# A change to a kernel

A Trainium2 kernel in raw Bass. Each change is traced through the code before it is run; then its result is given, and at the end why.

## The inputs

From the reference program:

~~~python
D_MODEL = 1024
BATCH = 1
SEQ = 512
DEPTH = 2
GRID_W = 64
CTX_LEN = 256
HEAD_DIM = 64
NA_HEADS = 6
NA_DIM = NA_HEADS * HEAD_DIM
NA_ROWS = 8
NA_COLS = 16
NA_QBLOCK = 16
NA_KSPAN = 32
HG_HEADS = 6
HG_DK = 64
HG_DV = 64
HG_DIM = HG_HEADS * HG_DV
HG_CHUNK = 64
CONV_DIM = 256
CONV_WIDTH = 3
MIX_DIM = NA_DIM + HG_DIM + CONV_DIM
N_EXPERTS = 16
EXPERT_DIM = 512
EC_CAPACITY_FACTOR = 2
ROPE_BASE = 10000.0
NORM_EPS = 1e-6
N_MOD = 6
N_A_LAYERS = DEPTH // 2
N_B_LAYERS = DEPTH - N_A_LAYERS
A_HEADS = D_MODEL // (2 * HEAD_DIM)
A_VDIM = 2 * HEAD_DIM
A_QK_WIDTH = A_HEADS * 2 * HEAD_DIM
A_V_WIDTH = A_HEADS * A_VDIM
B_HEADS = D_MODEL // HEAD_DIM
B_WIDTH = B_HEADS * HEAD_DIM
FFN_HIDDEN = 256 * ((8 * D_MODEL // 3 + 255) // 256)
BLOCK_Q = 128
NUM_BUCKETS = 32
MAX_DISTANCE = 128
N_MOD_2 = 9
EPS = 1e-6
_drawn_inputs = setup_inputs
def setup_inputs(seed=0):
    out = dict(first_inputs(seed))
    for name, value in second_inputs(seed + 1).items():
        if name != "x":
            out[name + "_2"] = value
    return out
def setup_inputs(seed=0):
    import zlib
    import numpy as np
    out = dict(_drawn_inputs(seed))
    spreads = {}
    factors = {'na_q_norm': 8.0,
     'na_k_norm': 8.0,
     'na_rpb': 6.395,
     'hg_norm': 3.269,
     'norm_g_2': 7.381,
     'a_lambda_2': 37.638,
     'a_subln_g_2': 25.517,
     'kv_ada_b_2': 7.976,
     'kv_norm_g_2': 8.0,
     'final_g_2': 8.079}
    for name, (base, spread) in spreads.items():
        noise = np.random.default_rng([zlib.crc32(name.encode()), seed]).standard_normal(out[name].shape)
        drawn = base * np.exp(spread * noise) if base else spread * noise
        out[name] = jnp.asarray(drawn.astype(out[name].dtype))
    for name, factor in factors.items():
        out[name] = (out[name] * factor).astype(out[name].dtype)
    return out
~~~

## The kernel

This version passes the check below. Parts that the changes do not touch are left out, as marked.

~~~python
from contextlib import ExitStack
import numpy as np
import concourse.bass as bass
from concourse import mybir
F32 = mybir.dt.float32
I32 = mybir.dt.int32
U32 = mybir.dt.uint32
F32R = mybir.dt.float32r
ALU = mybir.AluOpType
ACT = mybir.ActivationFunctionType
AX = mybir.AxisListType.X
P = 128
D = 1024
KT = D // P
NLAT, NCTX = 512, 256
# ... lines 16 to 20 left out
GRID_W, NA_ROWS, NA_COLS = 64, 8, 16
# ... lines 22 to 27 left out
N_EXP, EXP_DIM = 16, 512
CAP_LAT, CAP_CTX = 2 * NLAT // N_EXP, 2 * NCTX // N_EXP
N_MOD1, N_MOD2 = 6, 9
FFN = 2816
FT = FFN // P
# ... lines 33 to 37 left out
SLOTS = 8
TILE = KT * P
# ... lines 40 to 95 left out
def bias_tables(rpb):
# ... lines 97 to 99 left out
    for j, tiles in ((0, (3, 0)), (1, (0, 1)), (3, (2, 3))):
        qc = BLOCK * j + p % BLOCK
        first = np.clip(qc - NA_COLS // 2, 0, GRID_W - NA_COLS)
        for tile in tiles:
            kr, kc = (k // BLOCK, key_cols[tile][k % BLOCK]) if tile < 3 else (k % 64 // 8, 56 * (k // 64) + k % 8)
            inside = (kc >= first) & (kc < first + NA_COLS)
# ... lines 106 to 135 left out
FIRST = {}
# ... lines 137 to 146 left out
        self.sem = ctx.enter_context(nc.semaphore(name))
        self.count = 0
    def reserve(self, n):
        base = self.count
        self.count += n
        return base
def build(nc, wtile, wahead, wmod, wshift, conds, params, consts, rope, onehot, biases, x_in, out, dbg=None, dbg_name="X", upto=99, limit=10 ** 9):
    with ExitStack() as ctx:
        def sb(name, n):
            return ctx.enter_context(nc.sbuf_tensor(name, [P, n], F32))
        at_byte = {}
        def sb_split(name, n):
            at_byte[name] = (-(-nc.sbuf_base // 32) * 32, n)
            return sb(name, n)
        X = sb_split("X", KT * NTOK)
        H = sb_split("H", 8192)
        ring = sb_split("ring", SLOTS * TILE)
        PB = sb_split("PB", 23552)
        par = sb("par", N_PARAM)
        con = sb("con", N_CONST)
        modc = sb("modc", 2 * 72 + 36)
# ... lines 168 to 180 stand in the diff
        rel_rows = nc.dram_tensor("rel_rows", (A_HEADS, P, REL_W), F32, kind="Internal").ap()
        x_save = nc.dram_tensor("x_save", (P, KT * NTOK), F32, kind="Internal").ap()
        kv_save = nc.dram_tensor("kv_save", (P, 8192), F32, kind="Internal").ap()
        cond_save = nc.dram_tensor("cond_save", (1, 3 * D), F32, kind="Internal").ap()
        h_rows = [nc.dram_tensor(f"h_rows_{l}", (NTOK, D), F32, kind="Internal").ap() for l in range(DEPTH)]
        v_rows = [nc.dram_tensor(f"v_rows_{l}", (NLAT, NA_DIM), F32, kind="Internal").ap() for l in range(DEPTH)]
        frow_save = nc.dram_tensor("frow_save", (1, B_HEADS * NLAT), F32, kind="Internal").ap()
        sig = lambda name: Signal(ctx, nc, name)
        loaded = [ctx.enter_context(nc.semaphore(f"loaded{i}")) for i in range(SLOTS)]
        tile_used = ctx.enter_context(nc.semaphore("tile_used"))
# ... lines 191 to 204 left out
        down_ready, down_copied = sig("down_ready"), sig("down_copied")
# ... lines 206 to 214 left out
        mix_high, mix_low, mix_used, spread_ready = sig("mix_high"), sig("mix_low"), sig("mix_used"), sig("spread_ready")
        high_ready, low_ready = sig("high_ready"), sig("low_ready")
# ... lines 217 to 249 left out
        Xv = X[:, :].rearrange("p (k t) -> p k t", k=KT)
        Hv = H[:, 0:KT * NTOK].rearrange("p (k t) -> p k t", k=KT)
# ... lines 252 to 257 left out
        VN = PB[:, N_PT * NTOK:N_PT * NTOK + TT * NA_DIM].rearrange("p (t n) -> p t n", t=TT)
        VI = PB[:, N_PT * NTOK + TT * NA_DIM:N_PT * NTOK + 2 * TT * NA_DIM].rearrange("p (t n) -> p t n", t=TT)
        mcol = lambda which, i: mods[cur[0]][:, 72 * which + i:72 * which + i + 1]
        SG = small[:, 1536:2048]
# ... lines 262 to 265 left out
        MOD_WIN = [quarters(T[:, a:a + TILE]) for T, a in ((H, 6144), (H, 7168), (PB, 21504), (PB, 22528))]
        COND_FFN = Xv[:, 0:4, NLAT:NTOK]
        MOD_FFN = [quarters(spare[:, 0:TILE]), quarters(spare[:, TILE:2 * TILE]), Xv[:, 4:8, NLAT:NTOK]]
        def slot(g):
            return ring[:, (g % SLOTS) * TILE:(g % SLOTS + 1) * TILE]
        done = {"tensor": pe_done, "scalar": act_done, "vector": dve_done, "gpsimd": pool_done}
        seen = {e: {} for e in done}
        def stage(flowing=False, **programs):
            start = {e: s.count for e, s in done.items()}
            for name, program in programs.items():
                def body(eng, name=name, program=program):
                    for other, s in done.items():
# ... lines 278 to 294 left out
        first_tiles = lambda i: PB[:, 2048 + 2 * i * TILE:2048 + 2 * (i + 1) * TILE].rearrange("p (t n) -> p t n", t=2)
# ... lines 296 to 298 left out
        def _(sp):
# ... lines 300 to 303 left out
            def rows(i):
                sp.dma_start(X[:, 2 * i * NTOK:2 * (i + 1) * NTOK], x_in[:, 2 * i * NTOK:2 * (i + 1) * NTOK]).then_inc(x_in_part[i].sem, 16)
# ... lines 306 to 322 left out
            def refill(i, count):
                for j in range(count):
                    g = j + i * SLOTS
                    sp.wait_ge(tile_used, g - SLOTS + 1)
# ... lines 327 to 343 left out
        class Modulation:
            def __init__(self, runs, buffers, crows, steps, ready=0):
                self.jobs = [(MOD_FIRST[name] + i, which, col + i, width) for name, first, n, which, col, width in runs for i in range(first, first + n)]
# ... lines 347 to 367 left out
        def begin(squares):
# ... lines 369 to 395 left out
            def vec(eng):
                eng.wait_ge(params_in.sem, n_par)
                for d in range(2):
                    V(eng, nc.vector.tensor_tensor(tiny[:, 6 * d:6 * d + 3], lb0[d], lb1[d], ALU.max))
                    V(eng, nc.vector.tensor_tensor(tiny[:, 6 * d + 3:6 * d + 6], lb1[d], tiny[:, 6 * d:6 * d + 3], ALU.subtract))
                    ins = nc.vector.tensor_tensor(tiny[:, 6 * d:6 * d + 3], lb0[d], tiny[:, 6 * d:6 * d + 3], ALU.subtract)
# ... lines 402 to 427 left out
        OH, REL = spare[:, NTOK:NTOK + REL_W], spare[0:A_HEADS, NTOK + REL_W:NTOK + 2 * REL_W]
        LAM = [spare[:, 2 * NTOK + 2 * z:2 * NTOK + 2 * z + 2] for z in range(3)]
# ... lines 430 to 625 left out
        class NextNorm:
# ... lines 627 to 629 left out
            def vec(self, eng):
# ... lines 631 to 635 left out
                for k in range(KT):
                    eng.wait_ge(tile_high.sem, self.highs + k + 1)
                    nc.vector.scalar_tensor_tensor(SLIM[1][1](k, 0, NLAT), SLIM_TEMP(k, 0, NLAT), mcol(0, self.shift + k), SLIM[1][0](k, 0, NLAT).bitcast(F32),
                                                   ALU.add, ALU.subtract).then_inc(tile_normed.sem, 1)
# ... lines 640 to 651 left out
        def first_pair(eng, weights, out, src, parts, normed, order=range(KT), after=None):
# ... lines 653 to 661 left out
            for j in range(2):
# ... lines 663 to 667 left out
                mm.then_inc(tile_used, 1)
        def weight_parts(g0, n, high=lambda j: small_R[:, (j % 2) * TILE:(j % 2 + 1) * TILE], ahead=2, settled=None):
            low = lambda g: ring_R[:, (g % SLOTS) * TILE:(g % SLOTS + 1) * TILE]
            hi0, lo0 = high_ready.reserve(n), low_ready.reserve(n)
            def split_high(eng, j, copy=nc.scalar.copy):
                filled(eng, g0 + j)
                if j >= ahead:
                    eng.wait_ge(tile_used, g0 + j - ahead + 1)
                elif settled is not None:
                    eng.wait_ge(tile_used, settled)
                copy(high(j), slot(g0 + j)).then_inc(high_ready.sem, 1)
            def split_low(eng, j):
                eng.wait_ge(high_ready.sem, hi0 + j + 1)
                nc.vector.tensor_tensor(low(g0 + j), slot(g0 + j), high(j).bitcast(F32), ALU.subtract).then_inc(low_ready.sem, 1)
# ... lines 682 to 691 left out
        def project(name, first, n, src, dest, with_ctx, scale=1.0, weights=None, normed=None, beside=None, form=None, loads=None, inside=None, more=0, early=None, ahead=None):
            g0 = FIRST[name] + first
# ... lines 694 to 701 left out
            def ten(eng):
                if normed is not None:
                    first_pair(eng, weights, lambda j, w: bank[2 * j + w], src, lambda j: token_parts(with_ctx[j]), normed)
                for j in range(0 if normed is None else 2, n):
# ... lines 706 to 719 left out
                    mm.then_inc(tile_used, 1)
                    if inside is not None:
                        inside.ten(eng, j)
            def sca(eng):
                for j in range(0 if weights else 2):
                    split_high(eng, j)
                for j in range(n):
# ... lines 727 to 732 left out
                    eng.wait_ge(tile_used, g0 + j + 1)
# ... lines 734 to 742 left out
            def vec(eng):
                for j in range(0 if weights else 2):
                    split_low(eng, j)
                for j in range(n):
                    if j + 2 < n + more:
                        split_low(eng, j + 2)
                    if on_dve[j]:
                        eng.wait_ge(tile_used, g0 + j + 1)
# ... lines 751 to 769 left out
        def project_rows(name, first, groups, width, src, dest, n_tok, weights, freed, beside=None, inside=None, following=None, ahead=None):
            g0 = FIRST[name] + first
# ... lines 772 to 779 left out
            def ten(eng):
# ... lines 781 to 788 left out
                for j in range(n):
# ... lines 790 to 809 left out
                    mm.then_inc(tile_used, 1)
# ... lines 811 to 813 left out
            def sca(eng):
                for j in range(n):
# ... lines 816 to 825 left out
                    if j % 4 == 3:
                        eng.wait_ge(tile_used, g0 + j + 1)
                        for t in (2, 3, 4, 5, 0, 1) if n_tok == TT and j == n - 1 else range(n_tok):
                            nc.scalar.copy(dest(j // 4, t), bank[ob(j // 4, t)][:, 0:width]).then_inc(act_freed.sem, 1)
# ... lines 830 to 849 left out
        def residual(name, src, gate, with_ctx, parts_at, squares, loaded_x=None, rows=None, begun=None):
            g0 = FIRST[name]
# ... lines 852 to 859 left out
            def ten(eng):
# ... lines 861 to 867 left out
                for j in range(2, KT):
# ... lines 869 to 876 left out
                    mm.then_inc(tile_used, 1)
# ... lines 878 to 890 left out
            def vec(eng):
                for j in range(0 if begun else 2):
                    split_low(eng, j)
                for k in range(0 if begun else KT):
                    eng.wait_ge(tile_high.sem, normed[0] + k + 1)
                    high = parts_at[1][0](k, 0, end).bitcast(F32)
# ... lines 897 to 903 left out
                for j in range(KT):
                    if j + 2 < KT:
                        split_low(eng, j + 2)
                    eng.wait_ge(tile_used, g0 + j + 1)
# ... lines 908 to 912 left out
        class InputTiles:
# ... lines 914 to 1036 left out
            def move(self, eng):
                end = self.end
                eng.wait_ge(tile_used, FIRST[f"win_{self.l}"] + N_PT + 8)
# ... lines 1040 to 1050 left out
        VP = [PB[:, (T_Q + t) * NTOK:(T_Q + t) * NTOK + NA_DIM] for t in range(3)] + [PB[:, 2 * NTOK + 4 * LOCAL:2 * NTOK + 4 * LOCAL + NA_DIM]]
        BT = [spare[:, 256:256 + BIAS_PAIR], X[:, 0:BIAS_PAIR], X[:, BIAS_PAIR:2 * BIAS_PAIR]]
        def attention(units, S, ET, stats, sc_sets, turn_banks, odd_on_act=False, outputs=None):
# ... lines 1054 to 1128 left out
            def sca(eng):
                def copy_scale(u):
                    if u >= 0 and turned[u]:
# ... lines 1132 to 1134 left out
                        nc.scalar.copy(scale(u), ob(u)[:, P:2 * P]).then_inc(scale_copied.sem, 1)
                for u in range(n):
                    for r, tiles in enumerate(rounds(u)):
                        if r % 2 == 0 or odd_on_act:
                            ready, copied_, first = ((probsT_ready, probsT_copied, b_ta + n_a[u]), (hidT_ready, hidT_copied, b_td + n_d[u]))[r % 2]
                            eng.wait_ge(ready.sem, first + r // 2 + 1)
                            if u >= 2:
                                eng.wait_ge(out_ready.sem, b_or + u - 1)
                            nc.scalar.copy(ET[u % 2][:, tiles[0] * P:(tiles[-1] + 1) * P], bank[tb[r % 2]][:, 0:len(tiles) * P]).then_inc(copied_.sem, 1)
# ... lines 1144 to 1164 left out
            def vec(eng):
                for u in range(n + 2):
# ... lines 1167 to 1171 left out
                    if u < n:
                        for r, tiles in enumerate(rounds(u)):
                            if r % 2 and not odd_on_act:
# ... lines 1175 to 1177 left out
                                nc.vector.tensor_copy(ET[u % 2][:, tiles[0] * P:(tiles[-1] + 1) * P], bank[tb[1]][:, 0:len(tiles) * P]).then_inc(hidT_copied.sem, 1)
# ... lines 1179 to 1210 left out
        def neighbourhood(l):
            units = []
            for pair in range(NA_TILES):
                for j in range(NLAT // P):
# ... lines 1215 to 1220 left out
                    tiles = [VP[t] for t in near] + [VN[:, t, :] for t in (4, 5)]
# ... lines 1222 to 1247 left out
        def recurrence(l, need_ctx, moved, reload, weights):
# ... lines 1249 to 1404 left out
            def sca(eng):
# ... lines 1406 to 1456 left out
                def keys(u):
                    if leads[u]:
# ... lines 1459 to 1462 left out
                        nc.scalar.copy(keysT(u), bank[4][:, 0:P]).then_inc(probsT_copied.sem, 1)
                def copy_between(u):
                    if wanted[u]:
# ... lines 1466 to 1469 left out
                        nc.scalar.copy(acc(u).rearrange("p (o t) -> p o t", o=2), pair_of(x, 0)).then_inc(between_copied.sem, 1)
                def take(u):
                    c, v, ch, d, i = units[u]
                    if wanted[u] and d == 0:
                        eng.wait_ge(out_ready.sem, b_or + upto_w[u] + 1)
                        nc.scalar.copy(Hv[:, 3 + i, tok(u)], outb(u)[:, 0:P]).then_inc(out_copied.sem, 1)
# ... lines 1476 to 1486 left out
                def make_high(k):
                    if 3 <= k < 6:
                        eng.wait_ge(head_scaled.sem, b_hd + k - 2)
                    nc.scalar.copy(MIXED[1][0](k, 0, last_tok), Hv[:, k, 0:last_tok]).then_inc(tile_high.sem, 1)
# ... lines 1491 to 1560 left out
            def vec(eng):
                def low_log(k):
# ... lines 1563 to 1565 left out
                    nc.vector.tensor_tensor(key, raw, low, ALU.subtract).then_inc(gate_key.sem, 1)
# ... lines 1567 to 1584 left out
                def level_shift(k, m):
# ... lines 1586 to 1590 left out
                    nc.vector.tensor_tensor(side(lv, m, 1 - d), side(piece(zz(c), k), m, 1 - d), ref, ALU.subtract)
                    if m == 0:
                        eng.wait_ge(dve_step.sem, summed_at[k])
                    nc.vector.tensor_tensor(side(lv, m, d), side(piece(kk(c), k), m, d), ref, ALU.subtract).then_inc(expo_ready.sem, 1)
                def near_shift(k):
                    c = of(k)
                    v, q = by(piece(zz(c), k), 16), piece(qd(c), k)
                    V(eng, nc.vector.tensor_tensor(by(q, 16), v, v[:, :, 8:9].broadcast_to([P, v.shape[1], 16]), ALU.subtract))
# ... lines 1599 to 1651 left out
                def tile_low(k):
# ... lines 1653 to 1655 left out
                    nc.vector.tensor_tensor(MIXED[1][1](k, 0, last_tok), Hv[:, k, 0:last_tok], MIXED[1][0](k, 0, last_tok).bitcast(F32), ALU.subtract).then_inc(tile_normed.sem, 1)
# ... lines 1657 to 1723 left out
                if l == 0:
                    for d in range(2):
                        nc.vector.tensor_tensor(lbc[:, 12 + 3 * d:15 + 3 * d], tiny[:, 6 * d:6 * d + 3], lbc[:, 18 + 3 * d:21 + 3 * d], ALU.subtract)
            stage(tensor=ten, scalar=sca, vector=vec)
            return normed, weights, order_k, close
        class Routing:
# ... lines 1730 to 1792 left out
            def sca(self, eng):
                eng.wait_ge(router_summed.sem, self.b_rs + 1)
                nc.scalar.copy(self.by_expert[:, 0:NLAT], bank[7]).then_inc(router_copied.sem, 1)
                eng.wait_ge(shift_ready.sem, self.b_sh + 1)
                nc.scalar.activation(self.aff[:, 0:self.ntt, :], self.aff[:, 0:self.ntt, :], ACT.Exp).then_inc(exp_ready.sem, 1)
                for u in range(self.n_tok):
                    t, half = divmod(u, 2)
                    eng.wait_ge(tok_ready.sem, self.b_tk + u + 1)
                    nc.scalar.copy(self.HT[:, t, 512 * half:512 * half + 512], bank[self.tok_bank[u % 4]][:, :]).then_inc(tok_copied.sem, 1)
            def vec(self, eng):
# ... lines 1803 to 1808 left out
                nc.vector.tensor_tensor(aff[:, 0:ntt, :], self.logits, self.per_row(red[:, 0:ntt]), ALU.subtract).then_inc(shift_ready.sem, 1)
# ... lines 1810 to 1850 left out
        def experts(l, with_ctx, b_no):
            parts = token_parts(with_ctx)
            ROWS = CAP_LAT + CAP_CTX
            M = ROWS if with_ctx else CAP_LAT
            PAIRS, QUADS = N_EXP * CAP_LAT // P, N_EXP * CAP_CTX // P
            routing = Routing(l, with_ctx, b_no)
            gate_of, row_lat, row_ctx = routing.gate_of, routing.row_lat, routing.row_ctx
            OUTL = PB[:, 0:PAIRS * D].rearrange("p (e n) -> p e n", e=PAIRS)
            OUTC = PB[:, PAIRS * D:(PAIRS + QUADS) * D].rearrange("p (e n) -> p e n", e=QUADS)
            OUTL_R = PB_R[:, 0:PAIRS * D].rearrange("p (e n) -> p e n", e=PAIRS)
            OUTC_R = PB_R[:, PAIRS * D:(PAIRS + QUADS) * D].rearrange("p (e n) -> p e n", e=QUADS)
            high_at = (PAIRS + QUADS) * D
            rows_at = high_at + 2 * TILE
            XT = [PB[:, rows_at + b * D:rows_at + (b + 1) * D] for b in range(2)]
            OUTC_H = PB_R[:, 16384:16384 + QUADS * D].rearrange("p (e n) -> p e n", e=QUADS)
            SWL = H_R[:, 0:PAIRS * NLAT].rearrange("p (e n) -> p e n", e=PAIRS)
            SWC = H_R[:, PAIRS * NLAT:PAIRS * NLAT + QUADS * NCTX].rearrange("p (e n) -> p e n", e=QUADS)
            wide_at = PAIRS * NLAT + QUADS * NCTX
            g0 = FIRST[f"exp_{l}"]
            n_tiles = 12 * N_EXP
            AHEAD = 4
            high = [T[:, z + b * TILE:z + (b + 1) * TILE] for T, z in ((PB_R, high_at), (H_R, wide_at)) for b in range(2)]
            XG = [T.rearrange("p (k m) -> p k m", k=KT) for T in (small_R[:, 384:384 + KT * ROWS], H_R[:, wide_at + 2 * TILE:wide_at + 2 * TILE + KT * ROWS])]
            HIDT = [T.rearrange("p (f m) -> p f m", f=4) for T in (small_R[:, 1152:1152 + 4 * ROWS], PB_R[:, 23040:23040 + 4 * ROWS])]
            split_high, split_low, passes, _ = weight_parts(g0, n_tiles, lambda j: high[j % AHEAD], AHEAD)
            gate_tile = lambda e: 12 * e - 4 if e else 0
            down_tile = lambda e: 12 * e + (16 if e < N_EXP - 1 else 8)
            fresh = lambda e: range(gate_tile(e) + 4, gate_tile(e) + 8)
            middle = lambda e: range(gate_tile(e) + 8, min(gate_tile(e) + 12, n_tiles))
            later = lambda e: range(gate_tile(e) + 12, min(gate_tile(e) + 16, n_tiles)) if e else range(0)
            b_in = [z.reserve(16 * N_EXP // 2) for z in rows_in]
            b_ga, b_gh, b_gc = gath_ready.reserve(2 * N_EXP), sums_ready.reserve(2 * N_EXP), gath_copied.reserve(N_EXP)
            b_gt, b_hi, b_ht = gate_ready.reserve(N_EXP), hid_ready.reserve(N_EXP), hidT_ready.reserve(N_EXP)
# ... lines 1884 to 1890 stand in the diff
            mix_bank = (5, 0, 1, 2, 3, 4, 6, 7)
            def ten(eng):
                routing.ten(eng)
                def rows_turn(e):
                    eng.wait_ge(rows_in[e % 2].sem, b_in[e % 2] + 16 * (e // 2 + 1))
                    for h in range(2):
                        for k in range(4):
                            mm = nc.tensor.transpose(bank[h][:, k * ROWS:k * ROWS + M], XT[e % 2][0:M, (4 * h + k) * P:(4 * h + k + 1) * P], ident[0:M, 0:M])
                        mm.then_inc(gath_ready.sem, 1)
                def gate_up(e):
                    eng.wait_ge(gath_copied.sem, b_gc + e + 1)
                    for s in range(2):
                        for q in range(4):
# ... lines 1904 to 1909 left out
                            mm.then_inc(tile_used, 1)
# ... lines 1911 to 1915 left out
                def down(e):
                    eng.wait_ge(hidT_copied.sem, b_hc + e + 1)
                    if e:
                        eng.wait_ge(down_copied.sem, b_dc + e)
                    for f in range(4):
# ... lines 1921 to 1926 left out
                        mm.then_inc(tile_used, 1)
                rows_turn(0)
                for e in range(N_EXP):
                    gate_up(e)
                    if e + 1 < N_EXP:
                        rows_turn(e + 1)
                    if e:
                        down(e - 1)
# ... lines 1935 to 1956 stand in the diff
                    eng.wait_ge(mix_low.sem, b_ml + n_mix)
                    eng.wait_ge(spread_ready.sem, b_sw + n_mix)
                    for k in range(KT):
                        eng.wait_ge(out_copied.sem, b_mt + k + 1)
                        for g in range(QUADS):
                            for z, T in enumerate((OUTC_H, OUTC_R)):
                                mm = nc.tensor.matmul(bank[mix_bank[k]][:, 0:NCTX], T[:, g, k * P:(k + 1) * P], SWC[:, g, :],
                                                      start=(g == 0 and z == 0), stop=(g == QUADS - 1 and z == 1))
                        mm.then_inc(out_ready.sem, 1)
            def sca(eng):
                routing.sca(eng)
                for j in range(AHEAD):
                    split_high(eng, j)
                def take(e, h):
                    eng.wait_ge(gath_ready.sem, b_ga + 2 * e + h + 1)
                    nc.scalar.copy(XG[0][:, 4 * h:4 * h + 4, 0:M], gathered(h)).then_inc(sums_ready.sem, 1)
                def put(e):
                    eng.wait_ge(tile_used, g0 + down_tile(e) + 4)
                    r = slice(CAP_LAT * (e % 2), CAP_LAT * (e % 2) + CAP_LAT)
                    rc = slice(CAP_CTX * (e % 4), CAP_CTX * (e % 4) + CAP_CTX)
                    for s in range(2):
                        ins = nc.scalar.activation(OUTL[r, e // 2, 512 * s:512 * s + 512], bank[6 + s][0:CAP_LAT, :], ACT.Copy, scale=gate_of[0:CAP_LAT, e:e + 1])
# ... lines 1979 to 1981 left out
                    ins.then_inc(down_copied.sem, 1)
                take(0, 0)
                take(0, 1)
                for e in range(N_EXP):
                    for j in fresh(e):
                        split_high(eng, j)
                    eng.wait_ge(tile_used, g0 + gate_tile(e) + 4)
                    nc.scalar.activation(SG[0:M, :], bank[2][0:M, :], ACT.Silu).then_inc(gate_ready.sem, 1)
                    for j in middle(e):
                        split_high(eng, j)
                    if e + 1 < N_EXP:
                        take(e + 1, 0)
                        take(e + 1, 1)
                    for j in later(e):
                        split_high(eng, j)
                    if e:
# ... lines 1998 to 2011 stand in the diff
                routing.vec(eng)
                for j in range(AHEAD):
                    split_low(eng, j)
                def take(e, h):
                    eng.wait_ge(sums_ready.sem, b_gh + 2 * e + h + 1)
                    return nc.vector.tensor_tensor(XG[1][:, 4 * h:4 * h + 4, 0:M], gathered(h), XG[0][:, 4 * h:4 * h + 4, 0:M].bitcast(F32), ALU.subtract)
                def spread(g):
                    if g < PAIRS:
                        ins = nc.vector.tensor_scalar(SWL[:, g, :], cn("iota", 0, NLAT), row_lat[:, g:g + 1], None, ALU.is_equal)
                    else:
                        ins = nc.vector.tensor_scalar(SWC[:, g - PAIRS, :], cn("iota", 0, NCTX), row_ctx[:, g - PAIRS:g - PAIRS + 1], None, ALU.is_equal)
                    ins.then_inc(spread_ready.sem, 1)
                take(0, 0)
                take(0, 1).then_inc(gath_copied.sem, 1)
                for e in range(N_EXP):
# ... lines 2027 to 2030 left out
                    eng.wait_ge(tile_used, g0 + gate_tile(e) + 8)
                    eng.wait_ge(gate_ready.sem, b_gt + e + 1)
                    nc.vector.tensor_tensor(HID[0:M, :], SG[0:M, :], bank[3][0:M, :], ALU.mult).then_inc(hid_ready.sem, 1)
                    if e + 1 < N_EXP:
                        take(e + 1, 0)
                        take(e + 1, 1).then_inc(gath_copied.sem, 1)
                    for j in later(e):
                        split_low(eng, j)
                    if e < n_mix:
                        spread(e)
                    eng.wait_ge(prod_ready.sem, b_hh + e + 1)
# ... lines 2042 to 2048 stand in the diff
                for i, (a, b, w) in enumerate(parts):
                    for k in range(KT):
                        eng.wait_ge(out_ready.sem, b_mo + KT * i + k + 1)
                        nc.vector.scalar_tensor_tensor(Xv[:, k, a:b], bank[mix_bank[k]][:, 0:b - a], mcol(w, 40 + k),
                                                       Xv[:, k, a:b], ALU.mult, ALU.add).then_inc(out_copied.sem, 1)
            def poo(eng):
                routing.store(eng)
                eng.wait_ge(index_ready.sem, routing.b_ix + 1)
# ... lines 2057 to 2063 left out
        def latent_experts(l, with_ctx, b_no):
            M, PAIRS, HALF = CAP_LAT, N_EXP // 2, EXP_DIM // 2
            routing = Routing(l, with_ctx, b_no)
            gate_of, row_lat = routing.gate_of, routing.row_lat
            g0 = FIRST[f"exp_{l}"]
            tiles_at = lambda T, at, n: [T[:, at + i * TILE:at + (i + 1) * TILE] for i in range(n)]
            places = tiles_at(PB, 6144, 10) + tiles_at(PB, 20480, 2) + tiles_at(PB, 16384, 4) + tiles_at(H, 1024, 7) + tiles_at(spare, 0, 1)
            bounds = [0, 3, 6, 9, 12, 16, N_AHEAD]
            ring_no = lambda i: g0 + i - (i + 6) // 8
# ... lines 2073 to 2075 left out
            high, low = tiles_at(PB_R, 0, 2), tiles_at(PB_R, 2048, 2)
            one_hot = [H_R[:, b * NLAT:(b + 1) * NLAT] for b in range(2)]
            XT = [PB[:, 4096 + b * D:4096 + (b + 1) * D] for b in range(2)]
            XG = [small[:, b * KT * M:(b + 1) * KT * M].rearrange("p (k m) -> p k m", k=KT) for b in range(2)]
            gated, hidden = SG[:, 0:HALF], HID[:, 0:HALF]
            HIDT = PB[:, 22784:22784 + HALF].rearrange("p (c m) -> p c m", c=2)
            mixed_in = {2 * g + 3 + h: [[(g, 4 * h + 2 * i + k) for k in range(2)] for i in range(2)] for g in range(PAIRS - 2) for h in range(2)}
            mixed_in[N_EXP - 1] = [[(PAIRS - 2, 4 * i + k) for k in range(4)] for i in range(2)]
            last_bank = (5, 0, 1, 2, 3, 4, 6, 7)
            mix_bank = lambda g, k: bank[last_bank[k] if g == PAIRS - 1 else (5, 1)[k % 2]]
            n_mix = KT * PAIRS
            beside_turn = lambda e, i: mixed_in.get(e, [()] * 2)[i]
            b_in = [z.reserve(16 * PAIRS // 2) for z in rows_in]
            b_ga, b_gc = gath_ready.reserve(N_EXP), gath_copied.reserve(N_EXP)
            b_gt, b_hi, b_ht, b_hc = (z.reserve(N_EXP) for z in (gate_ready, hid_ready, hidT_ready, hidT_copied))
            b_mh, b_ml, b_sw = mix_high.reserve(2 * N_EXP), mix_low.reserve(2 * N_EXP), spread_ready.reserve(PAIRS)
            b_ms, b_ma = mix_summed.reserve(n_mix), mix_added.reserve(n_mix)
            def ten(eng):
# ... lines 2094 to 2109 left out
                def gate_up(e):
                    eng.wait_ge(gath_copied.sem, b_gc + e + 1)
                    for s in range(2):
                        for q in range(4):
# ... lines 2114 to 2119 left out
                            if not is_ahead(i):
                                mm.then_inc(tile_used, 1)
# ... lines 2122 to 2126 left out
                def down(e):
                    eng.wait_ge(hidT_copied.sem, b_hc + e + 1)
                    if e >= 2:
                        eng.wait_ge(mix_low.sem, b_ml + 2 * (e - 1))
                    for f in range(4):
# ... lines 2132 to 2136 left out
                        if not is_ahead(i):
                            mm.then_inc(tile_used, 1)
                def mix(g, k):
                    n = KT * g + k
                    if k == 0:
                        eng.wait_ge(spread_ready.sem, b_sw + g + 1)
                    if k in (0, 4):
                        eng.wait_ge(mix_low.sem, b_ml + 4 * g + (4 if k else 3))
                    if g < PAIRS - 1 and n >= 2:
                        eng.wait_ge(mix_added.sem, b_ma + n - 1)
                    if g == PAIRS - 1 and k == 0:
                        eng.wait_ge(mix_added.sem, b_ma + n)
                    for part in (high, low):
                        mm = nc.tensor.matmul(mix_bank(g, k), part[g % 2][:, k * P:(k + 1) * P], one_hot[g % 2], start=(part is high), stop=(part is low))
                    mm.then_inc(mix_summed.sem, 1)
                rows_turn(0)
                for e in range(N_EXP):
# ... lines 2154 to 2156 left out
                    for g, k in beside_turn(e, 0):
                        mix(g, k)
# ... lines 2159 to 2161 left out
                    for g, k in beside_turn(e, 1):
                        mix(g, k)
                down(N_EXP - 1)
                for k in range(KT):
                    mix(PAIRS - 1, k)
            def sca(eng):
                routing.sca(eng)
                def take(e):
                    eng.wait_ge(gath_ready.sem, b_ga + e + 1)
                    nc.scalar.copy(XG[e % 2].rearrange("p k m -> p (k m)"), bank[0]).then_inc(gath_copied.sem, 1)
                def put(e):
                    eng.wait_ge(tile_used, used(down_tile(e) + 3))
# ... lines 2174 to 2176 left out
                    for s in range(2):
                        at = slice(M * s, M * s + M)
                        nc.scalar.activation(high[e // 2 % 2][r, 512 * s:512 * s + 512], bank[6 + e % 2][at, :], ACT.Copy, scale=gate_of[at, e:e + 1]).then_inc(mix_high.sem, 1)
                take(0)
                for e in range(N_EXP):
                    eng.wait_ge(tile_used, used(in_tile(e) + 3))
# ... lines 2183 to 2188 left out
                    nc.scalar.copy(HIDT.rearrange("p c m -> p (c m)"), bank[4][:, 0:HALF]).then_inc(hidT_copied.sem, 1)
                put(N_EXP - 1)
            def vec(eng):
                routing.vec(eng)
                def spread(g):
                    nc.vector.tensor_scalar(one_hot[g % 2], cn("iota", 0, NLAT), row_lat[:, g:g + 1], None, ALU.is_equal).then_inc(spread_ready.sem, 1)
                def rest(e):
                    r = slice(M * (e % 2), M * (e % 2) + M)
                    for s in range(2):
                        eng.wait_ge(mix_high.sem, b_mh + 2 * e + s + 1)
                        cols = slice(512 * s, 512 * s + 512)
                        nc.vector.scalar_tensor_tensor(low[e // 2 % 2][r, cols], bank[6 + e % 2][M * s:M * s + M, :], gate_of[r, e:e + 1], high[e // 2 % 2][r, cols].bitcast(F32),
                                                       ALU.mult, ALU.subtract).then_inc(mix_low.sem, 1)
                def add(g, k):
                    eng.wait_ge(mix_summed.sem, b_ms + KT * g + k + 1)
                    nc.vector.scalar_tensor_tensor(Xv[:, k, 0:NLAT], mix_bank(g, k), mcol(0, 40 + k), Xv[:, k, 0:NLAT], ALU.mult, ALU.add).then_inc(mix_added.sem, 1)
                for e in range(N_EXP):
                    eng.wait_ge(tile_used, used(in_tile(e) + 7))
# ... lines 2207 to 2217 left out
                for k in range(KT):
                    add(PAIRS - 1, k)
            def poo(eng):
# ... lines 2221 to 2223 left out
                eng.wait_ge(tile_used, g0)
# ... lines 2225 to 2230 left out
                for g in range(PAIRS):
# ... lines 2232 to 2237 left out
            return lambda eng, k, w: eng.wait_ge(mix_added.sem, b_ma + n_mix - KT + k + 1)
        def swiglu_weights(l, s):
            high = [small_R[:, 0:TILE], PB_R[:, 2 * FT * NLAT:2 * FT * NLAT + TILE]]
            first = FIRST[f"ffi_{l}{s}"]
            return weight_parts(first, 2 * FT + KT * FT_TILES, lambda j: high[j % 2], settled=first - (1 if (l, s) != (0, 0) else 0))
        def swiglu(l, s, gate, weights, normed, squares, beside=None, freed=None):
            g0 = FIRST[f"ffi_{l}{s}"]
            n_in, n_out = 2 * FT, KT * FT_TILES
            HID2 = [PB_R[:, z * FT * NLAT:(z + 1) * FT * NLAT] for z in range(2)]
            SGF = [small[:, TILE + 512 * b:TILE + 512 * b + 512] for b in range(2)]
# ... lines 2248 to 2251 left out
            tile_out = lambda j: g0 + n_in + FT_TILES * (j + 1)
            hid = lambda z, p: HID2[z][:, p * NLAT:(p + 1) * NLAT]
            def ten(eng):
                first_pair(eng, weights, lambda j, w: bank[j], SLIM, lambda j: token_parts(False), normed)
                for p in range(1, FT):
# ... lines 2257 to 2260 left out
                    for z in range(2):
# ... lines 2262 to 2267 left out
                        mm.then_inc(tile_used, 1)
                for j in range(KT):
                    if j >= 2:
                        eng.wait_ge(dve_freed.sem, fv2 + j - 1)
                    for z in range(FT_TILES):
# ... lines 2273 to 2281 left out
                        mm.then_inc(tile_used, 1)
            def sca(eng):
                for p in range(FT):
                    split_high(eng, 2 * p + 2)
                    eng.wait_ge(tile_used, g0 + 2 * p + 1)
# ... lines 2287 to 2291 left out
                    nc.scalar.copy(hid(0, p), SGF[p % 2]).then_inc(hid_ready.sem, 1)
# ... lines 2293 to 2296 left out
            def vec(eng):
                for p in range(FT):
# ... lines 2299 to 2301 left out
                    eng.wait_ge(tile_used, g0 + 2 * p + 2)
# ... lines 2303 to 2310 left out
                    nc.vector.tensor_tensor(hid(1, p), SGF[p % 2], hid(0, p).bitcast(F32), ALU.subtract).then_inc(hid_split.sem, 1)
                def out(j):
                    eng.wait_ge(tile_used, tile_out(j))
# ... lines 2314 to 2334 left out
        OTOK = H[:, 0:4096].rearrange("p (j n) -> p j n", j=4)
        SQ = H[:, 4096:4608].rearrange("p (j n) -> p j n", j=4)
# ... lines 2337 to 2435 left out
        class Forget:
            high, low = PB_R[:, 20480:20656], PB_R[:, 20736:20912]
# ... lines 2438 to 2444 left out
            def sca(eng, j):
                if j == 2:
                    nc.scalar.copy(Forget.high, pr("fgate_w", 0, 176)).then_inc(forget_high.sem, 1)
            def vec(eng, j):
                if j == 4:
                    eng.wait_ge(forget_high.sem, 1)
                    nc.vector.tensor_tensor(Forget.low, pr("fgate_w", 0, 176), Forget.high.bitcast(F32), ALU.subtract).then_inc(forget_low.sem, 1)
# ... lines 2452 to 2478 left out
            def keep(eng):
# ... lines 2480 to 2483 left out
                nc.scalar.copy(FQ.rearrange("p j h -> p (j h)"), bank[3][:, 0:4 * B_HEADS]).then_inc(forget_kept.sem, 1)
# ... lines 2485 to 2488 left out
        def load_relative(eng):
            eng.wait_ge(rel_spread.sem, 16)
            eng.dma_start(BT2, bass.AP(tensor=rel_rows.tensor, offset=P - 1, ap=[[REL_W - 1, P], [P * REL_W, A_HEADS], [1, 2 * P]])).then_inc(rel_loaded.sem, 16)
# ... lines 2492 to 2524 left out
        for l in range(DEPTH):
# ... lines 2526 to 2528 left out
            if l:
                saved = x_saved.reserve(32) + 32
                cond_in = cond_loaded.reserve(16) + 16
                def keep(eng, k, w):
                    if w == 1 and k in (3, 7):
                        cols = slice((k - 3) * NTOK, (k + 1) * NTOK)
                        eng.dma_start(x_save[:, cols], X[:, cols]).then_inc(x_saved.sem, 16)
# ... lines 2536 to 2577 left out
            begun = recurrence(l, need_ctx, inside.conv, lambda eng, l=l: eng.dma_start(X[:, :], x_save if l else x_in).then_inc(x_loaded.sem, 16), weights)
# ... lines 2579 to 2585 left out
        if upto >= 20:
            for l in range(DEPTH):
# ... lines 2588 to 2599 left out
                first = (Modulation([("mod2_0", 16, 56, 0, 0, 1), ("mod2_1", 0, 24, 1, 0, 1)], MOD_FFN, [COND_FFN], 2 * FT, cond_in),
                         [(0, 1, 16, 56, pr("ada_b", 16, 56)), (1, 1, 0, 24, pr("ada_b", 72, 24))]) if l == 0 else None
                squares = Squares(None, False, SLIM_SQUARES, taken=KT - 1)
                swiglu(l, 0, 16, weights, normed, squares, first, (kv_saved.sem, 32) if l else None)
# ... lines 2604 to 2711 left out
~~~

## The check

Each version is built for the chip and then run in the instruction-level simulator with its race detector on. The run must end, and the outputs must be finite and agree with the reference within bounds. A version can fail by a data race, a semaphore race, a deadlock, NaN or inf, wrong values, a read of memory that it has not written, or a refusal by the build. The simulator fills memory that was never written with NaN and refuses most reads of bytes that still belong to an earlier tile.

## Change 1, to the kernel above

~~~diff
--- before.py
+++ after.py
@@ -168,13 +168,13 @@
         modn = sb("modn", 2 * 72)
         mods, cur = (modc, modn), [0]
         coef = sb("coef", 64)
-        spare = sb("spare", 2048)
+        spare = sb_split("spare", 2048)
         lbc = sb("lbc", 24)
         tiny = sb("tiny", 32)
         small = sb_split("small", 2048)
         picks = sb("picks", 48)
         rb = spare[:, 0:NTOK]
-        X_R, H_R, ring_R, PB_R, small_R = (nc.alloc_sbuf_tensor_at(f"{name}_r", [P, n], F32R, offset=byte) for name, (byte, n) in at_byte.items())
+        X_R, H_R, ring_R, PB_R, small_R, spare_R = (nc.alloc_sbuf_tensor_at(f"{name}_r", [P, n], F32R, offset=byte) for name, (byte, n) in (*((x, at_byte[x]) for x in ("X", "H", "ring", "PB", "small", "spare")),))
         psum = ctx.enter_context(nc.psum_tensor("psum", [P, 8 * 512], F32))
         bank = [psum[:, 512 * i:512 * i + 512] for i in range(8)]
         rel_once = nc.dram_tensor("rel_once", (A_HEADS, 1, REL_W), F32, kind="Internal").ap()
@@ -1884,7 +1884,11 @@
             b_hh, b_hc, b_dc = prod_ready.reserve(N_EXP), hidT_copied.reserve(N_EXP), down_copied.reserve(N_EXP)
             n_mix = PAIRS + (QUADS if with_ctx else 0)
             n_out = KT * len(parts)
-            b_mh, b_ml, b_mu, b_sw = mix_high.reserve(n_mix), mix_low.reserve(n_mix), mix_used.reserve(PAIRS - AHEAD), spread_ready.reserve(n_mix)
+            EARLY = 2
+            b_mh, b_ml, b_mu, b_sw = mix_high.reserve(n_mix), mix_low.reserve(n_mix), mix_used.reserve(1), spread_ready.reserve(n_mix)
+            apart = [spare_R[:, b * TILE:(b + 1) * TILE] for b in range(EARLY)]
+            mix_parts = apart + high + [apart[0], small_R[:, 0:TILE]]
+            mix_part = lambda g: mix_parts[g]
             b_mo, b_mt = out_ready.reserve(n_out), out_copied.reserve(n_out)
             gathered = lambda h: bank[h][:, 0:4 * ROWS].rearrange("p (k m) -> p k m", k=4)[:, :, 0:M]
             turned = bank[4][:, 0:4 * ROWS].rearrange("p (f m) -> p f m", f=4)[:, :, 0:M]
@@ -1935,22 +1939,27 @@
                     hidden_turn(e)
                 down(N_EXP - 1)
                 together = PAIRS - AHEAD
-                for g in range(together):
+                def mix(g, tiles, first):
                     eng.wait_ge(mix_high.sem, b_mh + g + 1)
                     eng.wait_ge(spread_ready.sem, b_sw + g + 1)
-                    if g == 0:
-                        eng.wait_ge(down_copied.sem, b_dc + N_EXP)
-                    for k in range(KT):
-                        nc.tensor.matmul(bank[mix_bank[k]], high[g % AHEAD][:, k * P:(k + 1) * P], SWL[:, g, :], start=(g == 0), stop=False)
+                    for k in tiles:
+                        nc.tensor.matmul(bank[mix_bank[k]], mix_part(g)[:, k * P:(k + 1) * P], SWL[:, g, :], start=first, stop=False)
                     eng.wait_ge(mix_low.sem, b_ml + g + 1)
-                    for k in range(KT):
+                    for k in tiles:
                         mm = nc.tensor.matmul(bank[mix_bank[k]], OUTL_R[:, g, k * P:(k + 1) * P], SWL[:, g, :], start=False, stop=False)
-                    mm.then_inc(mix_used.sem, 1)
+                    return mm
+                for g in range(EARLY):
+                    mix(g, range(KT - 2), g == 0)
+                eng.wait_ge(down_copied.sem, b_dc + N_EXP)
+                mix(0, range(KT - 2, KT), True).then_inc(mix_used.sem, 1)
+                mix(1, range(KT - 2, KT), False)
+                for g in range(EARLY, together):
+                    mix(g, range(KT), False)
                 eng.wait_ge(mix_low.sem, b_ml + PAIRS)
                 eng.wait_ge(spread_ready.sem, b_sw + PAIRS)
                 for k in range(KT):
                     for g in range(together, PAIRS):
-                        nc.tensor.matmul(bank[mix_bank[k]], high[g % AHEAD][:, k * P:(k + 1) * P], SWL[:, g, :], start=False, stop=False)
+                        nc.tensor.matmul(bank[mix_bank[k]], mix_part(g)[:, k * P:(k + 1) * P], SWL[:, g, :], start=False, stop=False)
                         mm = nc.tensor.matmul(bank[mix_bank[k]], OUTL_R[:, g, k * P:(k + 1) * P], SWL[:, g, :], start=False, stop=(g == PAIRS - 1))
                     mm.then_inc(out_ready.sem, 1)
                 if with_ctx:
@@ -1998,14 +2007,17 @@
                         put(e - 1)
                     eng.wait_ge(hidT_ready.sem, b_ht + e + 1)
                     nc.scalar.copy(HIDT[0][:, :, 0:M], turned).then_inc(prod_ready.sem, 1)
+                eng.wait_ge(down_copied.sem, b_dc + 2 * EARLY)
+                for g in range(EARLY):
+                    nc.scalar.copy(mix_part(g), OUTL[:, g, :]).then_inc(mix_high.sem, 1)
                 put(N_EXP - 1)
                 eng.wait_ge(down_copied.sem, b_dc + N_EXP)
-                for g in range(PAIRS):
-                    if g < AHEAD:
-                        eng.wait_ge(tile_used, g0 + n_tiles - AHEAD + g + 1)
-                    else:
-                        eng.wait_ge(mix_used.sem, b_mu + g - AHEAD + 1)
-                    nc.scalar.copy(high[g % AHEAD], OUTL[:, g, :]).then_inc(mix_high.sem, 1)
+                for g in range(EARLY, PAIRS):
+                    if g < EARLY + AHEAD:
+                        eng.wait_ge(tile_used, g0 + n_tiles - AHEAD + g - EARLY + 1)
+                    elif g == EARLY + AHEAD:
+                        eng.wait_ge(mix_used.sem, b_mu + 1)
+                    nc.scalar.copy(mix_part(g), OUTL[:, g, :]).then_inc(mix_high.sem, 1)
                 for g in range(n_mix - PAIRS):
                     nc.scalar.copy(OUTC_H[:, g, :], OUTC[:, g, :]).then_inc(mix_high.sem, 1)
             def vec(eng):
@@ -2042,7 +2054,7 @@
                     nc.vector.tensor_tensor(HIDT[1][:, :, 0:M], turned, HIDT[0][:, :, 0:M].bitcast(F32), ALU.subtract).then_inc(hidT_copied.sem, 1)
                 for g in range(PAIRS):
                     eng.wait_ge(mix_high.sem, b_mh + g + 1)
-                    nc.vector.tensor_tensor(OUTL_R[:, g, :], OUTL[:, g, :], high[g % AHEAD].bitcast(F32), ALU.subtract).then_inc(mix_low.sem, 1)
+                    nc.vector.tensor_tensor(OUTL_R[:, g, :], OUTL[:, g, :], mix_part(g).bitcast(F32), ALU.subtract).then_inc(mix_low.sem, 1)
                 for g in range(n_mix - PAIRS):
                     eng.wait_ge(mix_high.sem, b_mh + PAIRS + g + 1)
                     nc.vector.tensor_tensor(OUTC_R[:, g, :], OUTC[:, g, :], OUTC_H[:, g, :].bitcast(F32), ALU.subtract).then_inc(mix_low.sem, 1)
~~~

### Trace

1. Hunk inventory.
 - Hunk 1: `spare` goes through `sb_split`, and a float32r view `spare_R` joins the others, in an explicit name order.
 - Hunk 2: `EARLY = 2`. `mix_used` reserves 1 count. `mix_parts` lists 8 places in `spare_R`, `high` and `small_R[:, 0:1024]`.
 - Hunk 3 (tensor): early mixing of groups 0 and 1 into six banks before `down_copied` is complete, then the other two banks, then the rest. `mix_used` is incremented once.
 - Hunk 4 (scalar): two high copies move ahead of `put(N_EXP - 1)`, and the waits of the others are renumbered.
 - Hunk 5 (vector): the subtrahend becomes `mix_part(g)`.

2. Constants. CAP_LAT is 64 and CAP_CTX 32, so PAIRS = 16*64/128 = 8, QUADS = 4, ROWS = 96, n_tiles = 192 and together = 4. n_mix is 12 with context. `apart` is spare 0:1024 and 1024:2048, exactly the 2048 columns. `mix_parts` has 2+4+2 = 8 entries: g=0,1 use spare; g=2..5 use high[0..3]; g=6 uses spare 0:1024 again; g=7 uses small 0:1024. Every index 0..7 exists.

3. Does the new dictionary entry shift the views? `at_byte` now receives spare before small, but unpacking follows the literal order X, H, ring, PB, small, spare, which matches the six names on the left. `sb_split` records the base rounded up to 32 and then allocates, as for `small`. No column is added, so no space is lost. The names bind to the right bytes.

4. Operand legality. `nc.scalar.copy(mix_part(g), OUTL[:, g, :])` writes [128, 1024] SBUF to SBUF in float32r. The matmul stationary is a [128, 128] float32r slice against `SWL[:, g, :]`, 512 wide, one 2 KiB bank. Vector reads the same place bitcast to F32. These types equal those of `high`. Each place is written by scalar before `mix_high` counts, and its readers wait on `mix_high`.

5. Are the early OUTL rows complete? Scalar waits `b_dc + 4`. `put(e)` increments `down_copied` once per expert, on scalar. At this point put(0)..put(14) have been issued, and the value 4 can only mean experts 0..3, which write `e // 2` = 0 and 1, both halves. Copies g=0,1 read exactly these. put(15) later writes group 7, so it does not touch them.

6. Can early mixing hit a bank still being read? `mix_bank` entries 0..5 are banks 5,0,1,2,3,4.
 - Banks 0,1 (`gathered`): scalar's take(15) feeds `sums_ready`, vector's take(15) feeds `gath_copied`, and PE waits `b_gc + 16` in gate_up(15).
 - Bank 2: Silu feeds `gate_ready`. Bank 3: the vector multiply waits for that and feeds `hid_ready`. The tensor wait on `hid_ready` is in an unprinted part of hidden_turn, but vector's `hidT_copied` increment for expert 15 follows that multiply on the vector queue, and it waits for the hidden turn through `prod_ready`.
 - Bank 4: scalar's copy feeds `prod_ready`; vector's subtraction then feeds `hidT_copied`, and `down(15)` waits `b_hc + 16`.
 - Bank 5 has no printed user in the expert loop.
 All early mixing stands after down(15) in PE order, so those five banks are free.

7. Banks 6 and 7 hold down(15), which put(15) reads. They are tiles 6 and 7, excluded by `range(KT - 2)`. PE then waits `down_copied >= b_dc + 16` before `mix(0, range(KT - 2, KT), True)`. The removed `if g == 0` wait is thus retained where it is needed.

8. Accumulation flags. For banks 5,0..4: g=0 high has start True, g=0 low False, g=1 both False. For 6,7: g=0 high True, then False. Then g=2,3 on all eight, then g=4..7 with stop at the end. The Trainium skill's PSUM page says `first_mm` clears a whole bank on its quadrants; each bank gets exactly one start per group here, so no partial sum is lost. Each bank sums 8 groups, high and low once each.

9. Is there a wait cycle at the front? Scalar's early copies need only its own puts. Vector finishes e=15, waits `mix_high` 1 and 2, and gives `mix_low` 1 and 2. PE mix(0) and mix(1) need those and the earlier spreads. put(15) needs `tile_used` = g0 + 180+8+4 = g0+192, given in down(15), before any mix. Nothing turns back on itself.

10. Scalar's later copies. g=2 waits g0+192-4+2-2+1 = g0+189, when tile 188 (188 % 4 = 0, high[0]) is consumed; g=5 waits g0+192 for high[3]. Vector's `split_low` reads precede those matmuls by `low_ready`. The places agree.

11. Reuse of spare 0:1024 at g=6: scalar waits `mix_used >= b_mu+1`, on the last low matmul of mix(0, 6..7). Earlier PE reads of apart[0], tiles 0..5, precede it; the skill's TensorE page says matmuls complete in program order. Does vector still read apart[0] for g=0? mix(0) waited `mix_low` 1, so that subtraction is complete. The reservation of 1 equals the one increment.

12. g=7 overwrites small 0:1024 with no wait of its own. XG[0] is small 384:1152 and was read by gate_up(15); scalar passed `tile_used` g0+192 at g=5. Vector's reads of XG[0] precede `gath_copied`. HIDT[0], 1152:1536, lies outside. Does small 0:384 hold live routing data? In `latent_experts`, XG fills small 0:1024 while `gate_of` and `row_lat` are still needed, which suggests they live elsewhere, perhaps `picks`; their definitions are left out. All spreads end by e=11 and put(15) precedes g=7.

13. Tail of the tensor program: `mix_low >= b_ml + 8` implies eight high copies. mix_part(4..7) are high[2], high[3], apart[0] and small, none rewritten by the remaining scalar OUTC copies (PB 16384:20480). The last `mix_low` wait, n_mix, is unchanged.

14. Other users of spare and small: `rb`, bias tiles and modulation buffers belong to other stages by the printed lines. Could the next stage overwrite small 0:1024 or spare while PE still reads group 7 or 6? `stage` is non-flowing by default, with a loop over `done`, but its body and the experts call to it are left out. `weight_parts` defaults to small_R[:, 0:1024] for even j, so a flowing successor would matter; no printed line shows one here.

15. Weighing. Counts, banks, flags and reuse all close. The riskiest new access is PE writing banks 0..4 before put(15); it is closed by `eng.wait_ge(hidT_copied.sem, b_hc + e + 1)` and the `range(KT - 2)` split. The residue is the unprinted stage boundary for spare and small, a possible data race only. The forecast is a pass.

Verdict before the run: it passes the check (chance of passing: 75 in 100).

### Result

The version failed with a data race.

~~~text
RaceCondition: Single-core race (core 0)
WRITE(small_r_53) without proper synchronization with prior op READ(small_r_53) which is PE instruction #4626, but this WRITE is only synchronized with PE instructions through #4619.
Prior Instruction I-8392 :  PE Matmult out=[dt.float32@psum_set+3584:[[4096, 128], [1, 512]]] in=[dt.float32r@H_r_50_set+3584:[[8192, 128], [1, 512]], dt.float32r@small_r_53_set+896:[[2048, 128], [1, 128]]] start_tensor_calc=False stop_tensor_calc=False tile_size=(128, 128) tile_position=(0, 0) 
Current Instruction I-10137 : ACT TensorCopy wait:S[tile_used]>=232 out=[dt.float32r@small_r_53_set:[[2048, 128], [1, 1024]]] in=[dt.float32@ring_set:[[8192, 128], [1, 1024]]]  update:S[high_ready]++1
~~~

## Trying a fix

ACT I-10137 copies a ring tile into `small_R[:, 0:TILE]` and counts `high_ready`: a `split_high`, likely the next stage's first. Its wait, `tile_used` >= 232, counts weight tiles only. PE #4626 reads small column 896 with H column 3584: group 7's high matmul of tile 7. Eight matmuls per tile make #4619 the end of tile 6, so tile 7 is unordered. Step 14 raised this overlap but left it open. `mix_parts` ending in `small_R[:, 0:TILE]` set it off. Group 6 takes `apart[0]` in spare equally late. Late groups can take places the passing version kept readable to the end: `high`. Groups 6 and 7 can reuse `high[0]` and `high[1]` after groups 2 and 3.

~~~diff
--- before.py
+++ after.py
@@ -1886,7 +1886,7 @@
             n_out = KT * len(parts)
             EARLY = 2
-            b_mh, b_ml, b_mu, b_sw = mix_high.reserve(n_mix), mix_low.reserve(n_mix), mix_used.reserve(1), spread_ready.reserve(n_mix)
+            b_mh, b_ml, b_mu, b_sw = mix_high.reserve(n_mix), mix_low.reserve(n_mix), mix_used.reserve(PAIRS - EARLY - AHEAD), spread_ready.reserve(n_mix)
             apart = [spare_R[:, b * TILE:(b + 1) * TILE] for b in range(EARLY)]
-            mix_parts = apart + high + [apart[0], small_R[:, 0:TILE]]
+            mix_parts = apart + high + high[0:PAIRS - EARLY - AHEAD]
             mix_part = lambda g: mix_parts[g]
             b_mo, b_mt = out_ready.reserve(n_out), out_copied.reserve(n_out)
@@ -1952,8 +1952,8 @@
                     mix(g, range(KT - 2), g == 0)
                 eng.wait_ge(down_copied.sem, b_dc + N_EXP)
-                mix(0, range(KT - 2, KT), True).then_inc(mix_used.sem, 1)
+                mix(0, range(KT - 2, KT), True)
                 mix(1, range(KT - 2, KT), False)
                 for g in range(EARLY, together):
-                    mix(g, range(KT), False)
+                    mix(g, range(KT), False).then_inc(mix_used.sem, 1)
                 eng.wait_ge(mix_low.sem, b_ml + PAIRS)
                 eng.wait_ge(spread_ready.sem, b_sw + PAIRS)
@@ -2016,6 +2016,6 @@
                     if g < EARLY + AHEAD:
                         eng.wait_ge(tile_used, g0 + n_tiles - AHEAD + g - EARLY + 1)
-                    elif g == EARLY + AHEAD:
-                        eng.wait_ge(mix_used.sem, b_mu + 1)
+                    else:
+                        eng.wait_ge(mix_used.sem, b_mu + g - EARLY - AHEAD + 1)
                     nc.scalar.copy(mix_part(g), OUTL[:, g, :]).then_inc(mix_high.sem, 1)
                 for g in range(n_mix - PAIRS):
~~~

No mixing matmul reads `small` any more, and spare is last read by group 1, before #4619. `mix_used` reserves 2 and gets 2, from groups 2 and 3, whose `mix_low` waits also cover vector's reads of `high[0]` and `high[1]`. Those groups need only earlier copies, so no wait cycle forms. Early mixing of groups 0 and 1 stays. The remaining risk is spare holding live data, or being written by a left-out engine program. Chance of passing: 84 in 100.

The patched version passed the check.

The run confirms that the reported race is gone and that no other fault shows; the patched version was not run on a chip. The patch cures it and keeps the early mixing. Group 6's copy now waits for group 2's mix instead of group 0's, and group 7's for group 3's. The message did not show that group 6 had to leave `spare`, and no run tested that move alone.

## Why change 1 failed

A wait for a count orders a write after the reads that were complete before the increments it counts. A read issued after the last counted increment needs some other order before the write. The rule comes from the message and the code. Before the change, PE's reads of `small` in the expert loop ended in matmul groups that increment `tile_used`, so such a wait sufficed. The Trainium skill's architecture overview calls unsynchronised access by independent engines a real hazard, so wrong values are possible on a chip; that was not run.

The trace in hindsight. Step 14 went wrong. It asked whether a successor could overwrite `small_R[:, 0:1024]`, noted the default of `weight_parts`, and then closed with "no printed line shows one here", leaning on a non-flowing default. That assumed a stage boundary holds ACT back until PE has finished the mix.

The printed guard should have been tested directly: `split_high` waits on `filled` and, for its first tiles, at most on `eng.wait_ge(tile_used, settled)`. `mix` and the tail loop increment only `mix_used` and `out_ready`. `project(..., weights=None, ...)` with `range(0 if weights else 2)` also shows weight splits done outside the projection, hence possibly ahead of it.

Step 12 checked the earlier users of those bytes, not the later writer. Step 15 said that reuse closes, which is false for `small`. It named the residue yet forecast a pass, and the riskiest new access was PE's late read of `small`, not the early writes of the banks. Step 14's parallel doubt about `spare` was not settled for group 6, which the patched version moves to `high[0]`; groups 0 and 1 still use `apart`, and no race was reported there.

To carry over. When an operand moves into a buffer that later code also uses as staging, check that the next writer is ordered after the new last reader, by its own wait, by an earlier wait or chain of waits, or by an explicit drain; here `tile_used` counts weight tiles, and the mix matmuls never increment it.
